# A change to a kernel

A Trainium2 kernel in raw Bass. Each change is traced through the code before it is run; then its result is given, and at the end why.

## The inputs

From the reference program:

~~~python
D_MODEL = 1024
BATCH = 1
SEQ = 256
DEPTH = 2
CHUNK = 64
MIX_WIDTH = D_MODEL
A_HEADS = 4
A_DK = 128
A_DV = 128
B_HEADS = 4
B_DK = 64
B_DV = 128
GLA_RANK = 16
GLA_TAU = 16.0
C_HEADS = 4
C_DK = 64
C_DV = 128
ROPE_BASE = 10000.0
D_WIDTH = 512
D_BLOCKS = 8
D_BLOCK_DIM = D_WIDTH // D_BLOCKS
D_CONV = 4
RGLRU_C = 8.0
MOE_GROUPS = 4
MOE_EXPERTS_PER_GROUP = 8
MOE_N_EXPERTS = MOE_GROUPS * MOE_EXPERTS_PER_GROUP
MOE_TOPK = 2
MOE_DFF = 512
N_EVEN = (DEPTH + 1) // 2
N_ODD = DEPTH // 2
EPS = 1e-6
EVEN_SPLITS = (A_HEADS * A_DK, A_HEADS * A_DK, A_HEADS * A_DV, A_HEADS * A_DV,
               B_HEADS * B_DK, B_HEADS * B_DK, B_HEADS * B_DV, GLA_RANK, B_HEADS * B_DV)
EVEN_IN = sum(EVEN_SPLITS)
ODD_SPLITS = (C_HEADS * C_DK, C_HEADS * C_DK, C_HEADS * C_DV, C_HEADS * C_DV, D_WIDTH, D_WIDTH)
ODD_IN = sum(ODD_SPLITS)
kernel_name = 'hybrid_hgrn2_gla_retnet_rglru_hmoe'
~~~

The reference program's inputs, by name, type and shape:

~~~text
x: float32 [1, 256, 1024]
norm_mix: float32 [2, 1024]
norm_ffn: float32 [2, 1024]
norm_final: float32 [1024]
even_w_in: float32 [1, 1024, 3600]
hgrn_lb_logits: float32 [3, 512]
hgrn_norm_w: float32 [1, 512]
gla_w_up: float32 [1, 16, 256]
gla_b_up: float32 [1, 256]
gla_norm_w: float32 [1, 512]
even_w_out: float32 [1, 1024, 1024]
odd_w_in: float32 [1, 1024, 2560]
ret_norm_w: float32 [1, 512]
conv_w: float32 [1, 4, 512]
conv_b: float32 [1, 512]
rglru_w_r: float32 [1, 8, 64, 64]
rglru_b_r: float32 [1, 512]
rglru_w_i: float32 [1, 8, 64, 64]
rglru_b_i: float32 [1, 512]
rglru_lambda: float32 [1, 512]
odd_w_out: float32 [1, 1024, 1024]
moe_w_group: float32 [2, 1024, 4]
moe_b_group: float32 [2, 4]
moe_w_expert: float32 [2, 1024, 32]
moe_b_expert: float32 [2, 32]
moe_w1: float32 [2, 32, 1024, 512]
moe_w3: float32 [2, 32, 1024, 512]
moe_w2: float32 [2, 32, 512, 1024]
~~~

## The kernel

This version passes the check below. Parts that the changes do not touch are left out, as marked.

~~~python
from contextlib import ExitStack
import numpy as np
import concourse.bass as bass
from concourse import mybir
F32 = mybir.dt.float32
F32R = mybir.dt.float32r
I32 = mybir.dt.int32
U8 = mybir.dt.uint8
BF16 = mybir.dt.bfloat16
ACT = mybir.ActivationFunctionType
ALU = mybir.AluOpType
AX = mybir.AxisListType
P = 128
# ... lines 14 to 55 left out
SHAPE_CONSTS = {"ident": 128, "ones": 128, "row_of": 128, "col_of": KC, "before": 128, "iota": 256, "down4": 4,
                "swap": 128, "rope": 1024, "decay": 1536}
KEPT = {"ident": 128, "ones": 128, "before": 128, "iota": 256, "down4": 4}
LENT = {"swap": 128, "rope": 1024, "decay": 1536, "w_rg": 1024, "row_of": 128, "col_of": KC}
# ... lines 60 to 62 left out
    at, out = 0, {}
# ... lines 64 to 67 left out
def shape_constants():
# ... lines 69 to 83 left out
    parts = {"ident": np.eye(P), "row_of": (p[:, None] % (P // KC) == p[None, :] // KC),
             "col_of": (p[:, None] // (P // KC) == np.arange(KC)[None, :]), "before": (p[:, None] < p[None, :]), "ones": np.ones((P, P)),
             "swap": (p[:, None] == (p[None, :] ^ half)), "rope": rope, "decay": decay.reshape(P, -1),
# ... lines 87 to 97 left out
def trunk(nc, x_in, even_w_in, even_w_out, odd_w_in, odd_w_out, gla_w_up, rglru_w_r, rglru_w_i,
# ... lines 99 to 104 left out
    with ExitStack() as ctx:
# ... lines 106 to 110 left out
        sums_of_x = ctx.enter_context(nc.psum_tensor("sums_of_x", [P, Q, 512], F32))
        bank = [low_banks[:, q, :] for q in range(Q)] + [sums_of_x[:, q, :] for q in range(Q)]
# ... lines 113 to 118 left out
        x_at = -(-nc.sbuf_base // 32) * 32
        x = sb("x", [P, TT, D])
        act_at = -(-nc.sbuf_base // 32) * 32
        act_T = sb("act_T", [P, KC, T])
        assert act_at - x_at == 4 * HALF
        y_at = -(-nc.sbuf_base // 32) * 32
        y_T = sb("y_T", [P, KC, T])
        consts = sb("consts", [P, n_kept])
        vecs = sb("vecs", [P, n_vec])
        masks = sb("masks", [P, len(LEVELS) * P], U8)
        tok = sb("tok", [P, TT, D])
        gates = sb("gates", [P, TT, D])
        sums = sb("sums", [P, 2])
        root = sb("root", [P, 2])
        scale = sb("scale", [P, 2])
        scale_2 = sb("scale_2", [P, 2])
        lb_e = sb("lb_e", [P, 3, 4])
        lb_t = sb("lb_t", [P, 3, 4])
        head_ss = sb("head_ss", [P, 16])
        head_r = sb("head_r", [P, 16])
        head_m = sb("head_m", [P, 8])
        lent_from = -(-nc.sbuf_base // 32) * 32
        lent = sb("lent", [P, PIECE])
        w_rg = lent[:, lent_at["w_rg"][0]:lent_at["w_rg"][0] + 1024].rearrange("p (g m c) -> p g m c", g=2, m=4)
        sp = sb("sp", [P, 8, 4])
        counts = sb("counts", [1, NE], I32)
        zeros = sb("zeros", [P, T], BF16)
        spare = sb("spare", [P, 4])
        w_cols = sb("w_cols", [P, 2 * KC])
        def const(name, a=0, b=None):
            at, w = (kept_at if name in KEPT else lent_at)[name]
            return (consts if name in KEPT else lent)[:, at + a:at + (w if b is None else b)]
        up_pairs = nc.alloc_sbuf_tensor_at("up_pairs", [P, (lent_from - weights_at) // 4 + PIECE], F32, offset=weights_at)
        lent_place = (lent_from - weights_at) // 4
        x_place = (x_at - weights_at) // 4
        def up_slot(e):
            return ORDER[(e - (e > FOURTH)) % 3]
        def w1_place(e):
            return x_place if e == FOURTH else up_slot(e) * SLOT
        def w3_place(e):
            return lent_place if e == FOURTH else up_slot(e) * SLOT + PIECE
        def at_place(at):
            return up_pairs[:, at:at + PIECE]
        def up_view(e):
            first = at_place(w1_place(e))
            return bass.AP(first.tensor, first.offset, [first.ap[0], [512, KC], [w3_place(e) - w1_place(e), 2], [1, 512]])
        final_w = y_T[:, KC // 2:, :].rearrange("p k t -> p (k t)")
        def vec(name, a=0, b=None):
            at, w = vec_at[name]
            return vecs[:, at + a:at + (w if b is None else b)]
        ident = const("ident")
        rests = {unit: nc.alloc_sbuf_tensor_at(f"w_lo{unit}", [P, PIECE], F32R, offset=weights_at + 4 * (UNITS[unit][0] * SLOT + UNITS[unit][1]))
                 for unit in range(len(UNITS))}
        act_lo = nc.alloc_sbuf_tensor_at("act_lo", [P, KC, T], F32R, offset=act_at)
        y_lo = nc.alloc_sbuf_tensor_at("y_lo", [P, KC, T], F32R, offset=y_at)
        w_hi = nc.alloc_sbuf_tensor_at("w_hi", [P, 2, HALF], F32R, offset=weights_at + 4 * PIECE)
        act_hi = nc.alloc_sbuf_tensor_at("act_hi", [P, KC, T], F32R, offset=weights_at + 4 * 2 * PIECE)
        y_hi = nc.alloc_sbuf_tensor_at("y_hi", [P, KC, T], F32R, offset=weights_at + 4 * (2 * PIECE + HALF))
        def work(at, size):
            return weights[:, 2, at:at + size]
        qA, kA, bA = (work(i * 1024, 1024) for i in range(3))
        decA = [work(3072 + i * 1024, 1024) for i in range(2)]
        qB, kB, bB = (work(5120 + i * 512, 512) for i in range(3))
        low, w_up = work(6656, T), work(6912, T)
        masks_wide = weights[:, 2, 7168:7168 + len(LEVELS) * P]
        SA = work(8192, 1536)
        SB = work(9728, 1536)
        decB = [work(11264 + i * 512, 512) for i in range(2)]
        def head_squares(grp, a):
            return work((4096, 8192)[grp] + 512 * a, 512)
        restart, restart_B = decA[1], decB[1]
        def buffer_of(l, i):
            return 2 if STEPS[l][i - 1][1] is None else (i - (l == 0 and i > last_step(0, "b_low"))) % 2
        def step_parts(l, i):
            name, unit, half = STEPS[l][i - 1]
# ... lines 194 to 200 stand in the diff
        o1 = 7168 + 4 * DXW
        SC = work(o1, 1536)
        squares_of_heads = work(o1 + 1536, 1024)
        dg, gl = (work(o1 + 1536 + i * 1024, 1024) for i in range(2))
        assert o1 + 1536 + 2 * 1024 <= SLOT
        x_T = x[:, :, :].rearrange("p a d -> p (a d)").rearrange("p (k t) -> p k t", k=KC)
        squares = gates[:, :, :].rearrange("p a d -> p (a d)").rearrange("p (k t) -> p k t", k=KC)
        sumsq, row = y_T[:, 0, :], y_T[:, 1, :]
        def pair_of(v, b):
            return v[:, 2 * b:2 * b + 2, :]
        def pair_in_bank(b):
            return bank[b][:, :].rearrange("p (k t) -> p k t", k=2)
        def first_piece(l, k):
            _, raw_w, lo, hi = step_parts(l, 1 + k // 4)
            part = slice(k % 4 * 512, k % 4 * 512 + 512)
            return raw_w[:, part], lo[:, part], hi[:, part]
        free = {"y_T": (y_T[:, :, :].rearrange("p k t -> p (k t)"), 0), "gates": (gates[:, :, :].rearrange("p a d -> p (a d)"), 0)}
        def over(host, *shape):
            flat, at = free[host]
            size = int(np.prod(shape))
            free[host] = (flat, at + size)
            assert at + size <= TT * D
            v = flat[:, at:at + size]
            names = "abcd"[:len(shape)]
            return v.rearrange(f"p ({' '.join(names)}) -> p {' '.join(names)}", **dict(zip(names[1:], shape[1:])))
        free["y_T"] = (free["y_T"][0][:, 0:KC // 2 * T], 0)
        r_small = over("y_T", 2, 8, 4)
        r_rows = over("y_T", TT, ROUTE + FILLERS)
        r_left = over("y_T", TT, NE + FILLERS)
        r_wide = over("y_T", 2, TT, NE)
        r_tops, r_pair = over("y_T", TT, 8), over("y_T", TT, 8)
        r_cols = over("y_T", TT, 8)
        chosen = over("y_T", TT, NE)
        gate = over("y_T", TT, NE)
        logits_T = over("y_T", T)
        place = over("y_T", TT, NE)
        pick = over("gates", TT, PASS)
        spread = over("gates", TT, P)
        spread_T = over("gates", TT * P)
        got = over("gates", T)
        got_T = over("gates", 2, Q, PASS)
        silu = over("gates", P)
        hid = over("gates", P)
        hid_T = over("gates", Q, PASS)
        y_tok = over("gates", T)
        ident_loaded, vecs_loaded, route_w_loaded, w_up_loaded = map(sem, ("ident_loaded", "vecs_loaded", "route_w_loaded", "w_up_loaded"))
        w_picked, w_turned, w_cols_set = map(sem, ("w_picked", "w_turned", "w_cols_set"))
        consts_loaded, rg_loaded, final_w_loaded = map(sem, ("consts_loaded", "rg_loaded", "final_w_loaded"))
        x_loaded = [sem(f"x_loaded{a}") for a in range(TT)]
        half_loaded, piece_loaded = {}, {}
        for even, odd, parts in (("a_f", "d_x", 3), ("a_q", None, 2), ("even_out1", "odd_out0", 2)):
            for half in range(parts):
                both = sem(f"loaded_{even}_{odd}_part{half}")
                half_loaded[even, half], half_loaded[odd, half] = (both, 0), (both, 16)
        for even, odd in (("b_qk", "d_gate"), ("a_i", "c_v"), ("b_v", "c_g"), ("a_g", "c_qk"), ("even_out0", "odd_out1")):
            both = sem(f"loaded_{even}_{odd}")
            piece_loaded[even], piece_loaded[odd] = (both, 0), (both, 16)
        for name in ("b_low", "b_r"):
            piece_loaded[name] = (sem(f"loaded_{name}"), 0)
        def is_loaded(load):
            return load[0], load[1] + 16
        hi_set, step_done = Staged(sem("hi_set"), len(STEPS[0])), Staged(sem("step_done"), len(STEPS[0]) - 1)
        lo_set = Staged(sem("lo_set"), len(STEPS[0]))
        first_hi, first_lo = Staged(sem("first_hi"), KC), Staged(sem("first_lo"), KC)
        def splits_of(l, i):
            return 3 if i == 3 else 2 if (l, i) == (0, last_step(0, "b_low") + 1) else 1
        def rest_is_set(l, i):
            return lo_set.at(l, i)
        up_loaded = [sem(f"up_loaded_slot{s}") for s in range(SLOTS)]
        down_loaded = [sem(f"down_loaded_slot{s}") for s in range(SLOTS)]
        masks_loaded = sem("masks_loaded")
        pool_set, vector_step, scalar_step = map(sem, ("pool_set", "vector_step", "scalar_step"))
        squared = Staged(sem("squared"), 4)
        mean_set = Staged(sem("mean_set"), 1)
        rooted = Staged(sem("rooted"), 1)
# ... lines 276 to 303 left out
        qk_kept, swapped, rotated = map(sem, ("qk_kept", "swapped", "rotated"))
# ... lines 305 to 392 left out
        def _(sp_q):
# ... lines 394 to 527 left out
            n_lent = const_at["swap"][0]
# ... lines 529 to 543 left out
            sp_q.dma_start(consts[:, 2 * P:], shape_consts[:, n_first:n_lent]).then_inc(consts_loaded, 16)
# ... lines 545 to 548 left out
            sp_q.wait_ge(*step_done.at(0, last_step(0, "b_qk")))
            load_down(0, 2, ORDER[2])
            fourth_w3(0)
            sp_q.wait_ge(*step_done.at(0, last_step(0, "a_i")))
            piece("b_r", 3, even_w_in, C["b_r"])
            sp_q.wait_ge(*step_done.at(0, last_step(0, "b_v")))
            out_weights("even_out0", 0, even_w_out, 0)
            sp_q.wait_ge(*step_done.at(0, last_step(0, "a_g")))
            early_up(0)
            sp_q.wait_ge(scores_ready_A, 3 + len(LEVELS))
            load_w(0, 0, moe_w1, w1_place(0), up_loaded[up_slot(0)])
            for half in range(2):
                sp_q.wait_ge(*step_done.at(0, last_step(0, "b_r") - 1 + half))
                out_half("even_out1", 3, even_w_out, 4, half)
                if half == 0:
                    sp_q.wait_ge(scores_ready_B, 2 * (len(LEVELS) + 2))
                    sp_q.wait_ge(*heads_mean.at(0, 1))
                    load_w(0, 0, moe_w3, w3_place(0), up_loaded[up_slot(0)])
            half_down(0, 1, 0, down_loaded[ORDER[1]])
            sp_q.wait_ge(*heads_mean.at(0, 2))
            first_experts(0)
            load_experts(0)
            C = ODD_COLS
            up_to(NE - 3)
            for e in (NE - 3, NE - 2):
                sp_q.wait_ge(up_loaded[up_slot(e)], up_count(0, e))
            sp_q.wait_ge(down_loaded[ORDER[(NE - 3) % 3]], down_count(0, NE - 3))
            sp_q.wait_ge(*fourth_up.at(0, 48))
            sp_q.wait_ge(up_done, up_to(NE - 2))
            piece("d_x", 0, odd_w_in, C["d_x"])
            piece("c_qk", 1, odd_w_in, C["c_qk"])
            piece("d_gate", 2, odd_w_in, C["d_gate"])
            sp_q.dma_start(lent[:, 0:lent_at["w_rg"][0]], shape_consts[:, n_lent:]).then_inc(consts_loaded, 16)
            piece("c_g", 3, odd_w_in, C["c_g"])
            up_to(NE - 1)
            sp_q.wait_ge(*step_done.at(1, last_step(1, "d_x")))
            piece("c_v", 0, odd_w_in, C["c_v"])
            sp_q.wait_ge(*step_done.at(1, last_step(1, "c_qk")))
            early_up(1)
            sp_q.wait_ge(*step_done.at(1, last_step(1, "d_gate")))
            load_down(1, 2, ORDER[2])
            sp_q.wait_ge(ret_ready, 4)
            load_w(1, 0, moe_w1, w1_place(0), up_loaded[up_slot(0)])
            sp_q.wait_ge(*step_done.at(1, last_step(1, "c_v")))
            out_weights("odd_out1", 0, odd_w_out, 4)
            sp_q.wait_ge(ret_kept, 4)
            fourth_w3(1)
            for half in range(2):
                sp_q.wait_ge(*step_done.at(1, last_step(1, "c_g") - 1 + half))
                out_half("odd_out0", 3, odd_w_out, 0, half)
                if half == 0:
                    sp_q.wait_ge(*y_rest.at(1, 4))
                    load_w(1, 0, moe_w3, w3_place(0), up_loaded[up_slot(0)])
            half_down(1, 1, 0, down_loaded[ORDER[1]])
            sp_q.wait_ge(*heads_mean.at(1, 1))
            first_experts(1)
            load_experts(1)
            sp_q.wait_ge(final_set_v, 1)
            sp_q.dma_start(out[0, P:2 * P, :], tok[:, 1, :]).then_inc(out_stored, 16)
        @block.gpsimd
        def _(pool):
            pool.memset(w_up, 0.0).then_inc(pool_set, 1)
            pool.memset(zeros[:, :], 0.0).then_inc(pool_set, 1)
            pool.memset(restart, 1.0).then_inc(pool_set, 1)
            pool.wait_ge(pool_set, 3)
            pool.memset(restart.rearrange("p (n t) -> p n t", t=P)[:, :, 0:1], 0.0).then_inc(pool_set, 1)
            pool.memset(restart_B, 1.0).then_inc(pool_set, 1)
            pool.wait_ge(pool_set, 5)
            pool.memset(restart_B.rearrange("p (n t) -> p n t", t=P)[:, :, 0:1], 0.0).then_inc(pool_set, 1)
            pool.wait_ge(masks_loaded, 16)
            pool.tensor_copy(masks[:, :], masks_wide).then_inc(pool_set, 1)
            pool.wait_ge(*raw_kept.at(1, 1))
            pool.memset(w_rg[:, :, :, :], 0.0).then_inc(pool_set, 1)
            pool.wait_ge(pool_set, 8)
            for g, w in enumerate((rglru_w_r, rglru_w_i)):
# ... lines 624 to 629 stand in the diff
                pe.wait_ge(w_picked, 2)
                for l in range(2):
                    ins = pe.matmul(bank[0][:, KC * l:KC * (l + 1)], sumsq[:, 0:P] if l == 0 else sumsq[:, P:2 * P], const("col_of"),
                                    start=True, stop=True)
                ins.then_inc(w_turned, 1)
            def turn_tokens():
                for a in range(TT):
                    if a:
                        turn_norm_weights()
                    pe.wait_ge(x_loaded[a], 16)
                    for k in range(KC):
                        ins = pe.transpose(chunk_in_bank(k)[:, a * P:(a + 1) * P], x[:, a, k * P:(k + 1) * P], ident)
                        if a and k % 2:
                            ins.then_inc(turned, 1)
            def three(dst, a_hi, a_lo, b_hi, b_lo, start, stop, shared=False):
                pe.matmul(dst, a_hi, b_hi, start=start, stop=False, skip_group_check=shared)
                pe.matmul(dst, a_hi, b_lo, start=False, stop=False, skip_group_check=shared)
                return pe.matmul(dst, a_lo, b_hi, start=False, stop=stop, skip_group_check=shared)
            def first_channels(l):
                for k in range(KC):
                    _, lo, hi = first_piece(l, k)
                    pe.wait_ge(*first_lo.at(l, k + 1))
                    pe.wait_ge(act_rest, KC * l + k + 1)
                    for m in range(4):
                        cols = slice(m * P, (m + 1) * P)
                        ins = three(bank[m][:, 0:T], hi[:, cols], lo[:, cols], act_hi[:, k, :], act_lo[:, k, :],
                                    k == 0, k == KC - 1)
                    if k % 4 == 3:
                        ins.then_inc(step_done.sem, 1)
            def by_channel(l, i, banks, midway=None):
                _, _, lo, hi = step_parts(l, i)
                half = STEPS[l][i - 1][2]
                pe.wait_ge(*rest_is_set(l, i))
                for m, b in enumerate(banks):
                    if midway:
                        midway(m)
                    for j in range(4):
                        k, cols = half * 4 + j, slice(j * 512 + m * P, j * 512 + m * P + P)
                        ins = three(bank[b][:, 0:T], hi[:, cols], lo[:, cols], act_hi[:, k, :], act_lo[:, k, :],
                                    k == 0, k == KC - 1)
                ins.then_inc(step_done.sem, 1)
            def low_rank():
                w = work(LOW_AT, KC * P).rearrange("p (k c) -> p k c", k=KC)[:, :, 0:LOW]
                pe.wait_ge(*is_loaded(piece_loaded["b_low"]))
                for half in range(2):
                    for part in (act_hi, act_lo):
                        for j in range(Q):
                            k = half * Q + j
                            ins = pe.matmul(bank[0][LOW * j:LOW * (j + 1), 0:T], w[:, k, :], part[:, k, :].bitcast(F32),
                                            start=(half == 0 and part is act_hi), stop=(half == 1 and part is act_lo),
                                            tile_position=(0, LOW * j), skip_group_check=True)
                ins.then_inc(step_done.sem, 1)
            def by_token(l, i, banks, midway=None):
                _, _, lo, hi = step_parts(l, i)
                half = STEPS[l][i - 1][2]
                pe.wait_ge(*rest_is_set(l, i))
                for a, b in enumerate(banks):
                    if midway and a:
                        midway()
                    for j in range(4):
                        k, cols, rows = half * 4 + j, slice(j * 512, (j + 1) * 512), slice(a * P, (a + 1) * P)
                        ins = three(bank[b][:, :], act_hi[:, k, rows], act_lo[:, k, rows], hi[:, cols], lo[:, cols],
                                    k == 0, k == KC - 1)
                ins.then_inc(step_done.sem, 1)
            def turn_y(l, first, at_bank):
                for b in range(2):
                    for j in range(2):
                        k = first + 2 * b + j
                        for a in range(TT):
                            at = j * T + a * P
                            ins = pe.transpose(bank[at_bank + b][:, at:at + P], gates[:, a, k * P:(k + 1) * P], ident)
                    ins.then_inc(y_turned.sem, 1)
            def norms_of_tokens(s, b):
                pe.wait_ge(*squares_added.at(s - 1, 1))
                for a in range(TT):
                    ins = pe.matmul(bank[b][:, a:a + 1], squares[:, 0, a * P:(a + 1) * P], const("ones", 0, 1), start=True, stop=True)
# ... lines 706 to 776 left out
            def even_mixer():
# ... lines 778 to 780 left out
                pe.matmul(bank[ROW_BANK][:, T:2 * T], const("ones"), sumsq, start=True, stop=True).then_inc(row_ready.sem, 1)
# ... lines 782 to 847 left out
                                if cross:
                                    query = queries[rows, m, P:2 * P]
                                elif i:
                                    query, size = second_halves(query, LEVELS[i - 1]), 64
                                at = (a * 2 + m) * size
                                ins = pe.matmul(bank[(1, 3)[parity] if i % 2 else 6 + parity][:, at:at + size], key, query,
                                                start=True, stop=True)
                                if a == tiles[-1] and m == 1:
                                    ins.then_inc(scores_ready_B, 1)
                scores_A(0)
                by_channel(0, 7, range(4, 8))
                scores_A(1)
                for i in range(2, len(LEVELS) + 2):
                    project(6 + i)
                    scores_A(i)
                    scores_B(i - LAG)
                scores_B(len(LEVELS) + 1 - LAG + 1)
                SAv = SA.rearrange("p (b h t) -> p b h t", b=3, h=HEADS)
                SBv = SB.rearrange("p (q b m t) -> p q b m t", q=2, b=3, m=2)
                def heads(grp):
                    for a in range(TT):
                        for h in range(HEADS):
                            blocks = [(0, 0)] if a == 0 else [(2, 0), (1, 1)]
                            for j, (b, src) in enumerate(blocks):
                                S = SAv[:, b, h, :] if grp == 0 else SBv[:, h % 2, b, h // 2, :]
                                v = tok[:, src, grp * 512 + h * P:grp * 512 + (h + 1) * P]
                                ins = pe.matmul(bank[2 * a + grp][:, h * P:(h + 1) * P], S, v,
                                                start=(j == 0), stop=(j == len(blocks) - 1))
                        ins.then_inc(heads_ready.sem, 1)
                pe.wait_ge(scores_kept_A, 2 + len(LEVELS))
                pe.wait_ge(cross_kept_A, 1)
                pe.wait_ge(*proj_kept.at(0, 2))
                heads(0)
                project(15, lambda: scores_B(len(LEVELS) + 1))
                pe.wait_ge(*y_ready.at(0, 8))
                pe.wait_ge(cross_kept_B, 2)
                turn_y(0, 0, 6)
                pe.wait_ge(scores_kept_B, 2 * (len(LEVELS) + 1))
                pe.wait_ge(*proj_kept.at(0, 4))
                heads(1)
                def turn_second():
                    pe.wait_ge(*y_ready.at(0, 16))
                    turn_y(0, 4, 6)
                pe.wait_ge(*y_rest.at(0, 2))
                project_out(0, 16, first=True, midway=lambda: pe.wait_ge(*proj_kept.at(0, 8)))
                pe.wait_ge(*y_rest.at(0, 4))
                project_out(0, 17, midway=turn_second)
                pe.wait_ge(*y_rest.at(0, 6))
                project_out(0, 18)
                pe.wait_ge(*y_rest.at(0, 8))
                finish_out(0, 19)
            def odd_mixer():
                keep_warm(6, 0)
                first_channels(1)
                pe.wait_ge(*raw_kept.at(1, 4))
                def norms_midway(m):
                    if m == 2:
                        pe.wait_ge(dx_kept, 4)
                        norms_of_tokens(2, 0)
                def row_midway(m):
                    if m == 1:
                        pe.wait_ge(*row_scaled.at(1, 2))
                        pe.matmul(bank[1][:, 0:T], const("ones"), sumsq, start=True, stop=True).then_inc(row_ready.sem, 1)
                by_channel(1, 3, range(4, 8), norms_midway)
                by_channel(1, 4, range(4, 8), row_midway)
                def open_gates(pair):
                    pe.wait_ge(conv_done, 2 * pair + 2)
                    for g in range(2):
                        for j in range(2):
                            m = 2 * pair + j
                            ins = pe.matmul(bank[2 * g + pair][:, j * T:(j + 1) * T], w_rg[:, g, m, :],
                                            xc[:, m * T:(m + 1) * T], start=True, stop=True)
                        ins.then_inc(rg_ready, 1)
                def gates_read(m):
                    if m == 2:
                        pe.wait_ge(rg_gated, 6)
# ... lines 924 to 933 stand in the diff
                rotv = rot.rearrange("p (z m t) -> p z m t", z=2, m=2)
                pe.wait_ge(rg_gated, 8)
                pe.wait_ge(rotated, 1)
                for b, (s0, t0) in enumerate(((0, 0), (P, P), (0, P))):
                    for m in range(2):
                        for parity in range(2):
                            rows = slice(64 * parity, 64 * parity + 64)
                            at = (b % 2 * 2 + m) * P
                            ins = pe.matmul(bank[(4 if b == 2 else 2) + parity][:, at:at + P], rotv[rows, 1, m, s0:s0 + P],
                                            rotv[rows, 0, m, t0:t0 + P], start=True, stop=True)
                            if b and m == 1:
                                ins.then_inc(ret_ready, 1)
                pe.wait_ge(dg_kept, 4)
                for i in (7, 8):
                    by_token(1, i, (6, 7))
                by_token(1, 9, (0, 1))
                SCv = SC.rearrange("p (q b m t) -> p q b m t", q=2, b=3, m=2)
                pe.wait_ge(ret_kept, 4)
                pe.wait_ge(*proj_kept.at(1, 2))
                for a in range(TT):
                    for h in range(HEADS):
                        blocks = [(0, 0)] if a == 0 else [(2, 0), (1, 1)]
                        for j, (b, src) in enumerate(blocks):
                            ins = pe.matmul(bank[2 + a][:, h * P:(h + 1) * P], SCv[:, h % 2, b, h // 2, :],
                                            tok[:, src, h * P:(h + 1) * P], start=(j == 0), stop=(j == len(blocks) - 1))
                    ins.then_inc(heads_ready.sem, 1)
                by_token(1, 10, (0, 1))
                pe.wait_ge(*y_rest.at(1, 4))
                project_out(1, 11, first=True)
                def turn_retention():
                    pe.wait_ge(*y_ready.at(1, 8))
                    pe.wait_ge(*proj_kept.at(1, 4))
                    turn_y(1, 0, 0)
                project_out(1, 12, midway=turn_retention)
                pe.wait_ge(*y_rest.at(1, 8))
                project_out(1, 13)
                finish_out(1, 14)
            def route(l):
                def begin_sums(b):
                    for k in (2 * (b - X_BANK), 2 * (b - X_BANK) + 1):
                        ins = pe.matmul(chunk_in_bank(k), ident, act_T[:, k, :], start=(k % 2 == 0), stop=True, skip_group_check=True)
                    return ins
                if l == 0:
                    begin_sums(5)
                    pe.wait_ge(*mean_set.at(1, 1))
                    begin_sums(4)
                pe.wait_ge(*chosen_set.at(l, 1))
                pe.wait_ge(consts_loaded, 16)
                pe.matmul(bank[0][:, 0:NE], const("before"), chosen[:, 0, :], start=True, stop=True)
                pe.matmul(bank[0][:, NE:2 * NE], const("before"), chosen[:, 1, :], start=True, stop=False)
                pe.matmul(bank[0][:, NE:2 * NE], const("ones"), chosen[:, 0, :], start=False, stop=True)
                pe.matmul(bank[0][:, 64:64 + NE], const("ones"), chosen[:, 0, :], start=True, stop=False)
                pe.matmul(bank[0][:, 64:64 + NE], const("ones"), chosen[:, 1, :], start=False, stop=True).then_inc(ranks_ready.sem, 1)
                if l == 0:
                    pe.wait_ge(*x_kept.at(0, 2))
                    begin_sums(6)
                    begin_sums(7).then_inc(sums_begun, 1)
            def experts(l):
                def start():
                    if l == 1:
                        pe.wait_ge(*mean_set.at(3, 1))
                        keep_warm(4, 2)
                    pe.wait_ge(*x_kept.at(l, 4))
                    pe.wait_ge(*routed.at(l, 2))
                def expert(e, like, turn, passes):
                    last, slot = like == NE - 1, ORDER[like % 3]
                    up = up_view(like)
                    down = weights[:, slot, 2 * PIECE:].rearrange("p (c d) -> p c d", c=Q)
                    all_up, all_down = up_count(l, like) + 32 * turn, down_count(l, like) + 16 * turn
                    def body(base, n, read_tokens):
                        pe.wait_ge(picked, 2 * n + 2)
                        for a in range(TT):
                            for q in range(Q):
                                ins = pe.matmul(bank[0][PASS * q:PASS * (q + 1), 0:T], pick[:, a, :], tok[:, a, q * T:(q + 1) * T],
                                                start=(a == 0), stop=(a == TT - 1), tile_position=(0, PASS * q), skip_group_check=True)
# ... lines 1009 to 1076 left out
        def _(act):
# ... lines 1078 to 1221 left out
            def odd_mixer():
# ... lines 1223 to 1232 left out
                for m in range(4):
                    act.copy(raw[:, m * T:(m + 1) * T], bank[4 + m][:, 0:T]).then_inc(qk_kept, 1)
# ... lines 1235 to 1352 left out
        def _(dve):
            steps = [0]
            def mark(ins):
                steps[0] += 1
                ins.then_inc(vector_step, 1)
            def link(ins):
                mark(ins)
# ... lines 1360 to 1379 left out
            def norm_columns():
                dve.wait_ge(ident_loaded, 32)
                dve.wait_ge(vecs_loaded, 16)
                for l in range(2):
                    w = vec("norm_mix", KC * l, KC * (l + 1))
                    tt(sumsq[:, l * P:(l + 1) * P].rearrange("p (h n) -> p h n", n=KC),
                       const("row_of").rearrange("p (h n) -> p h n", n=KC), w.unsqueeze(1).to_broadcast([P, P // KC, KC]),
# ... lines 1387 to 1430 left out
            def finish_mix(l):
# ... lines 1432 to 1443 left out
                mark(tt(squares[:, 7, :], act_T[:, 7, :], act_T[:, 7, :], ALU.mult))
# ... lines 1445 to 1485 left out
            def even_mixer():
# ... lines 1487 to 1601 left out
                gap_B(7)
                keep_B(5)
                decay_B(7)
                gap_B(8)
                keep_B(6)
                decay_B(8)
                keep_B(7)
                def mean_heads(grp):
                    for a in range(TT):
                        b = 2 * a + grp
                        dve.wait_ge(*heads_squared.at(0, 2 * grp + a + 1))
                        mark(dve.tensor_reduce(head_ss[:, 4 * b:4 * b + 4],
                                               head_squares(grp, a).rearrange("p (h c) -> p h c", h=HEADS), AX.X, ALU.add))
                    dve.wait_ge(vector_step, steps[0])
                    part = by_group(head_ss, grp)
                    ts(part, part, 1.0 / P, EPS, ALU.mult, ALU.add).then_inc(heads_mean.sem, 1)
                def norm_heads(grp):
                    dve.wait_ge(*heads_root.at(0, grp + 1))
                    part = by_group(head_r, grp)
                    link(dve.reciprocal(part, part))
                    for a in range(TT):
                        b = 2 * a + grp
                        if grp:
                            dve.wait_ge(*proj_kept.at(0, 7 + a))
                        for h in range(HEADS):
                            y = gates[:, a, grp * 512 + h * P:grp * 512 + (h + 1) * P]
                            stt(y, bank[b][:, h * P:(h + 1) * P], head_r[:, 4 * b + h:4 * b + h + 1], y,
                                ALU.mult, ALU.mult).then_inc(y_ready.sem, 1)
                mean_heads(0)
                dve.wait_ge(gates_open, 1)
                norm_heads(0)
                rest_step(0, 16)
                y_scale(0, 0, 6, vec("even_w"))
                mean_heads(1)
                rest_step(0, 17)
                norm_heads(1)
                rest_step(0, 18)
                y_scale(0, 2, 6, vec("even_w"))
                rest_step(0, 19)
                finish_mix(0)
            def odd_mixer():
                add_squares(2, 1)
                rest_step(1, 3)
                mark(dve.memset(dx[:, :, 0:3], 0.0))
                add_squares(2, 2)
                add_squares(2, 3)
                add_chunk(1).then_inc(squares_added.sem, 1)
                rest_step(1, 4)
                tokens_mean(2, 0)
                token_scale(1)
                dve.wait_ge(*row_ready.at(1, 1))
                link(dve.tensor_copy(row, bank[1][:, 0:T]))
                dve.wait_ge(dx_kept, 4)
                for pair in range(2):
                    both = slice(2 * pair, 2 * pair + 2)
                    link(tt(dx[:, both, 3:3 + T], dx[:, both, 3:3 + T], row.unsqueeze(1).to_broadcast([P, 2, T]), ALU.mult))
                    for j in range(CONV):
                        for n in range(2):
                            m = 2 * pair + n
                            o = xc[:, m * T:(m + 1) * T]
                            w = vec("conv_w", 4 * j + m, 4 * j + m + 1)
                            if j == 0:
                                mark(ts(o, dx[:, m, 0:T], w, vec("conv_b", m, m + 1), ALU.mult, ALU.add))
                            else:
                                dve.wait_ge(vector_step, steps[0] - (1 if j < CONV - 1 else 1 - n))
                                ins = stt(o, dx[:, m, j:j + T], w, o, ALU.mult, ALU.add)
                                if j < CONV - 1:
                                    mark(ins)
                                else:
                                    ins.then_inc(conv_done, 1)
                tt(scale_2[:, :], scale[:, :], scale[:, :], ALU.mult).then_inc(scale_2_set, 1)
                rest_step(1, 5)
                tables = const("rope").rearrange("p (w z t) -> p w z t", w=2, z=2)
                dve.wait_ge(consts_loaded, 32)
                dve.wait_ge(qk_kept, 4)
# ... lines 1677 to 1685 stand in the diff
                dve.wait_ge(rg_gated, 8)
                dve.wait_ge(conv_done, 4)
                link(tt(xc, xc, ii, ALU.mult))
                rest_step(1, 7)
                dve.wait_ge(a_done, 4)
                dve.wait_ge(th_root, 1)
                link(stt(th, rr, 1.0, th, ALU.add, ALU.mult))
                link(tt(xc, xc, th, ALU.mult))
                for m in range(4):
                    part = slice(m * T, (m + 1) * T)
                    mark(dve.tensor_tensor_scan(ii[:, part], rr[:, part], xc[:, part], 0.0, ALU.mult, ALU.add))
                dve.wait_ge(dg_kept, 4)
                dgm = dg.rearrange("p (m t) -> p m t", m=4)
                tt(dgm, dgm, row.unsqueeze(1).to_broadcast([P, 4, T]), ALU.mult).then_inc(dg_scaled, 1)
                rest_step(1, 8)
                decay = const("decay").rearrange("p (q c) -> p q c", q=2)
                SCq = SC.rearrange("p (q c) -> p q c", q=2)
                for j, (q, a, b, bk) in enumerate(((0, 0, 512, 2), (1, 0, 512, 3), (0, 512, 768, 4), (1, 512, 768, 5))):
                    dve.wait_ge(ret_ready, j + 1)
                    tt(SCq[:, q, a:b], bank[bk][:, 0:b - a], decay[:, q, a:b], ALU.mult).then_inc(ret_kept, 1)
                dve.wait_ge(dg_squared, 1)
                dve.wait_ge(dg_scaled, 1)
                stt(gl, gl, 1.0, dg, ALU.add, ALU.mult).then_inc(dg_inner, 1)
                rest_step(1, 9)
                dve.wait_ge(dg_tanh, 1)
                link(stt(gl, gl, 1.0, dg, ALU.add, ALU.mult))
                link(stt(dg, ii, 0.5, gl, ALU.mult, ALU.mult))
                dgv = dg.rearrange("p (k t) -> p k t", k=4)
                link(dve.tensor_copy(y_hi[:, 4:8, :], dgv))
                for k in range(4):
                    tt(y_lo[:, 4 + k, :], dgv[:, k, :], y_hi[:, 4 + k, :].bitcast(F32), ALU.subtract).then_inc(y_rest.sem, 1)
                rest_step(1, 10)
                for a in range(TT):
                    dve.wait_ge(*heads_ready.at(1, a + 1))
                    hv = bank[2 + a][:, :].rearrange("p (h c) -> p h c", h=HEADS)
                    mean = head_m[:, 4 * a:4 * a + 4]
                    link(dve.tensor_reduce(mean, hv, AX.X, ALU.add))
                    link(ts(mean, mean, 1.0 / P, scale[:, a:a + 1], ALU.mult, ALU.mult))
                    stt(gates[:, a, 512:1024].rearrange("p (h c) -> p h c", h=HEADS), hv, scale[:, a:a + 1],
                        mean.unsqueeze(2).to_broadcast([P, HEADS, P]), ALU.mult, ALU.subtract).then_inc(centred, 1)
                rest_step(1, 11)
                for a in range(TT):
                    dve.wait_ge(*heads_squared.at(1, a + 1))
                    mark(dve.tensor_reduce(head_ss[:, 4 * a:4 * a + 4],
                                           squares_of_heads[:, a * 512:(a + 1) * 512].rearrange("p (h c) -> p h c", h=HEADS), AX.X, ALU.add))
                dve.wait_ge(vector_step, steps[0])
                ts(head_ss[:, 0:8], head_ss[:, 0:8], 1.0 / P, EPS, ALU.mult, ALU.add).then_inc(heads_mean.sem, 1)
                dve.wait_ge(*heads_root.at(1, 1))
                link(dve.reciprocal(head_r[:, 0:8], head_r[:, 0:8]))
                rest_step(1, 12)
                for a in range(TT):
                    dve.wait_ge(*proj_kept.at(1, 3 + a))
                    for h in range(HEADS):
                        y = gates[:, a, h * P:(h + 1) * P]
                        stt(y, gates[:, a, 512 + h * P:512 + (h + 1) * P], head_r[:, 4 * a + h:4 * a + h + 1], y,
                            ALU.mult, ALU.mult).then_inc(y_ready.sem, 1)
                rest_step(1, 13)
                y_scale(1, 0, 0, vec("ret_w"))
                rest_step(1, 14)
                finish_mix(1)
            def route(l):
                marks, gap, e4, others = (r_small[:, :, j, :] for j in range(4))
                g, lm, row = r_rows[:, :, 0:NG], r_rows[:, :, NG:ROUTE], r_rows[:, :, NG:]
                below, e32 = r_wide[:, 0], r_wide[:, 1]
                top_g, top_mark, sum_g, total = (r_cols[:, :, j:j + 1] for j in range(4))
                mark(dve.memset(r_rows[:, :, ROUTE:], FILLER))
                mark(dve.memset(r_pair[:, :, :], FILLER))
                dve.wait_ge(*logits_turned.at(l, 1))
                dve.wait_ge(*scale_set.at(l, 1))
                dve.wait_ge(consts_loaded, 16)
                for a in range(TT):
                    stt(r_rows[:, a, 0:ROUTE], bank[ROUTE_BANKS[l][1]][:, a * 64:a * 64 + ROUTE], scale[:, a:a + 1],
                        vec("b_route", l * ROUTE, (l + 1) * ROUTE), ALU.mult, ALU.add).then_inc(rows_kept.sem, 1)
                dve.wait_ge(vector_step, steps[0])
                dve.wait_ge(*rows_kept.at(l, 2))
                link(dve.tensor_reduce(top_g, g, AX.X, ALU.max))
                for a in range(TT):
                    mark(stt(marks[:, a], g[:, a], top_g[:, a], const("down4"), ALU.is_equal, ALU.mult))
# ... lines 1764 to 1766 left out
                for a in range(TT):
                    v = lm[:, a].rearrange("p (g e) -> p g e", g=NG)
                    mark(stt(v, others[:, a].unsqueeze(2).to_broadcast([P, NG, NE_G]), -BIG1, v, ALU.mult, ALU.add))
                dve.wait_ge(vector_step, steps[0])
                for a in range(TT):
                    mark(dve.max(r_tops[:, a, :], lm[:, a, :]))
# ... lines 1773 to 1775 left out
                for a in range(TT):
                    mark(dve.match_replace(r_left[:, a, :], r_pair[:, a, :], row[:, a, :], TAKEN))
# ... lines 1778 to 1781 left out
                mark(dve.tensor_reduce(sum_g, e4, AX.X, ALU.add))
# ... lines 1783 to 1793 left out
            def experts(l, w):
                def expert(e, like, turn, passes):
                    def body(base, n, read_tokens):
                        numbers = const("iota")[:, bass.ds(base.with_bounds(max_val=T - PASS), PASS)]
# ... lines 1798 to 1884 left out
~~~

## The check

Each version is built for the chip and then run in the instruction-level simulator with its race detector on. The run must end, and the outputs must be finite and agree with the reference within bounds. A version can fail by a data race, a semaphore race, a deadlock, NaN or inf, wrong values, a read of memory that it has not written, or a refusal by the build. The simulator fills memory that was never written with NaN and refuses most reads of bytes that still belong to an earlier tile.

## Change 1, to the kernel above

~~~diff
--- before.py
+++ after.py
@@ -194,7 +194,7 @@
             slot, at = UNITS[unit]
             part = slice(half * HALF, (half + 1) * HALF)
             return name, weights[:, slot, at + part.start:at + part.stop], rests[unit][:, part], w_hi[:, buffer_of(l, i), :]
-        raw, rot, tmp = (work(i * 1024, 1024) for i in range(3))
+        raw, rot, tmp, turned_raw = (work(i * 1024, 1024) for i in range(4))
         xc, rr, ii, th = (work(4096 + i * 1024, 1024) for i in range(4))
         DXW = T + 4
         dx = work(7168, 4 * DXW).rearrange("p (m t) -> p m t", m=4)
@@ -624,6 +624,9 @@
                 for half in range(2):
                     pool.dma_start(w_rg[64 * half:64 * half + 64, g, :, 64 * half:64 * half + 64],
                                    w[0, half:8:2].rearrange("m d e -> d m e")).then_inc(rg_loaded, 16)
+            pool.wait_ge(qk_kept, 4)
+            for at in range(0, P, 32):
+                pool.dma_start(turned_raw[at ^ 32:(at ^ 32) + 32, :], raw[at:at + 32, :]).then_inc(swapped, 16)
         @block.tensor
         def _(pe):
             def turn_norm_weights():
@@ -924,10 +927,6 @@
                 pe.wait_ge(rg_loaded, 64)
                 open_gates(0)
                 pe.wait_ge(qk_kept, 4)
-                pe.wait_ge(consts_loaded, 32)
-                for j in range(2):
-                    pe.matmul(bank[4 + j][:, :], const("swap"), raw[:, j * 512:(j + 1) * 512],
-                              start=True, stop=True).then_inc(swapped, 1)
                 open_gates(1)
                 by_channel(1, 5, (6, 7, 0, 1), gates_read)
                 by_channel(1, 6, (6, 7, 0, 1))
@@ -1677,9 +1676,9 @@
                 tmpv, rawv, rotv = (z.rearrange("p (z m t) -> p z m t", z=2, m=2) for z in (tmp, raw, rot))
                 mark(tt(tmpv, rawv, tables[:, 0].unsqueeze(2).to_broadcast([P, 2, 2, T]), ALU.mult))
                 rest_step(1, 6)
-                dve.wait_ge(swapped, 2)
+                dve.wait_ge(swapped, 64)
                 for z in range(2):
-                    mark(tt(rotv[:, z], bank[4 + z][:, :].rearrange("p (m t) -> p m t", m=2),
+                    mark(tt(rotv[:, z], turned_raw[:, z * 512:(z + 1) * 512].rearrange("p (m t) -> p m t", m=2),
                             tables[:, 1, z:z + 1].to_broadcast([P, 2, T]), ALU.mult))
                 dve.wait_ge(vector_step, steps[0])
                 tt(rot, rot, tmp, ALU.add).then_inc(rotated, 1)
~~~

### Trace

1. The diff, hunk by hunk.
 - Hunk 1 adds `turned_raw`, the fourth of `work(i * 1024, 1024)`, which is `weights[:, 2, 3072:4096]`.
 - Hunk 2 ends the gpsimd block with a wait on `qk_kept` and four DMAs `raw` to `turned_raw`, each adding 16 to `swapped`.
 - Hunk 3 removes from PE `wait_ge(consts_loaded, 32)` and two matmuls into banks 4 and 5 that added 1 each to `swapped`.
 - Hunk 4 makes VectorE wait for `swapped` at 64 and read `turned_raw[:, z*512:(z+1)*512]` in place of `bank[4 + z]`.

2. The extent of the new buffer. raw is 0..1024, rot 1024..2048, tmp 2048..3072 and turned_raw 3072..4096. The next name is `xc` at 4096, then rr 5120, ii 6144, th 7168 minus its start at 7168-1024... the starts need care: `work(4096 + i * 1024, 1024)` for i = 0..3 gives xc 4096, rr 5120, ii 6144, th 7168.

3. That last start meets `dx = work(7168, 4 * DXW)`, so th and dx share bytes already in the passing code; th is used after the convolution. Neither touches 3072..4096. `SC`, `dg`, `gl` and `squares_of_heads` begin at o1 = 7168 + 4*260 = 8208 or above. No printed odd-mixer name lies in 3072..4096. Nothing is allocated anew, so space does not grow.

4. Who used 3072..4096 before? In layer 0 it is `decA[0]`, then expert weights. `x` holds TT*D = 2048 floats and the assert gives `act_at - x_at == 4 * HALF`, so HALF is 2048, and PIECE is two halves, 4096. A w1 load into slot 2 therefore covers 0..4096, the whole of raw, rot, tmp and turned_raw. Could the Pool DMA overwrite a w1 that PE still reads?
 - Pool does `pool.wait_ge(qk_kept, 4)`, fed by `act.copy(raw[...], bank[4 + m][:, 0:T]).then_inc(qk_kept, 1)`.
 - Those copies read the q/k projections that PE makes in `by_channel(1, 4, ...)`, after the layer 0 experts. The Trainium skill, on the TensorEngine, states that matmuls start and complete in program order, so the expert matmuls are finished. The expert loads were complete before PE read them.
 - `raw` itself lies in the same w1 piece. The ACT wait before the copies is in lines left out, but the copies cannot take correct values from banks 4..7 without PE's completed step. The region is free at the new write.

5. The next write over the buffer. SP does `sp_q.wait_ge(ret_ready, 4)` and then `load_w(1, 0, moe_w1, w1_place(0), ...)`, up to 4096 floats from the slot's start. If that slot is 2, it covers raw and turned_raw. The chain is: four DMAs finish, `swapped` is 64, VectorE reads turned_raw, both products are marked, `dve.wait_ge(vector_step, steps[0])`, `rotated` becomes 1, PE passes `wait_ge(rotated, 1)`, and the last of the two b = 1 and two b = 2 increments brings ret_ready to 4. Both the DMA reads of raw and the VectorE reads of turned_raw precede the load. Closed by `tt(rot, rot, tmp, ALU.add).then_inc(rotated, 1)` after the waits. `early_up(1)` follows the c_qk step; its destination is in lines left out. If it landed in 0..4096 of slot 2 it would already destroy live raw.

6. The loop by hand. `range(0, P, 32)`:
 - at = 0: at ^ 32 = 32, `turned_raw[32:64] <- raw[0:32]`.
 - at = 32: 0, `turned_raw[0:32] <- raw[32:64]`.
 - at = 64: 96, `turned_raw[96:128] <- raw[64:96]`.
 - at = 96: 64, `turned_raw[64:96] <- raw[96:128]`.
 Precedence: `(at ^ 32) + 32` is bracketed, and `at ^ 32` as the slice start stands alone. All 128 partitions are written once, 1024 columns each, so no NaN is left and destinations are disjoint.

7. Is this the same permutation? A matmul gives lhsT.T @ rhs, so out[m] = sum over p of swap[p, m]*raw[p]. With `p[:, None] == (p[None, :] ^ half)` that is raw[m ^ half]. `half` is set in a line left out. C_DK is 64 and two heads sit on a tile (`rows = slice(64 * parity, ...)`), so rotary halves are 32 partitions apart and half = 32 is what the layout requires. The DMA gives turned_raw[m] = raw[m ^ 32]. Values match, as plain fp32 moves.

8. Semaphore count. 4 DMAs x 16 = 64, and the wait is for 64. Four in flight share one semaphore; is that a partial-count hazard? The Trainium skill's DMA page warns that an intermediate value does not say which bytes landed. Here the only printed wait is for the full sum, which needs every increment of every DMA. PE's two increments are gone, so `swapped` has one kind of incrementer and starts at zero. The old threshold 2 does not remain in a printed line.

9. Source readiness. `m in range(4)` writes raw[:, m*256:(m+1)*256], each with an increment on the copy itself; four make all 1024 columns. Pool waits for 4. While the DMAs read raw, VectorE also only reads it: `mark(tt(tmpv, rawv, ...))`, output in 2048..3072. `rot` at 1024..2048 is separate. These two reads of `raw`, in SBUF, need no order between them.

10. DMA legality. Both sides are SBUF F32 with partitions from dim 0, 32 rows of contiguous 4096 bytes, no cast, no transpose. GpSimd may issue it. Neither side is PSUM. Descriptor counts are tiny.

11. Removed PE wait on consts_loaded. Which PE operands needed it? `swap`, in the lent part, which only the removed matmuls read in the printed code. `ones` and `before` are kept constants, from earlier loads; w_rg has `pe.wait_ge(rg_loaded, 64)`. VectorE still has `dve.wait_ge(consts_loaded, 32)` before rope and decay. The later `fourth_w3(1)` overwrite of lent waits for `ret_kept, 4`, after that VectorE wait, so the constants' DMA has finished.

12. Banks 4 and 5 without the swap matmuls. Their q/k contents are read by ACT, and PE keeps `pe.wait_ge(qk_kept, 4)`. Then `by_channel(1, 5, (6, 7, 0, 1), gates_read)` uses 6, 7, 0, 1, safe for 6 and 7 through that same wait. The b = 2 score matmuls write bank 4 + parity after `rotated`, each with start=True. No reader of banks 4 and 5 is left in between.

13. VectorE operands. `turned_raw[:, z*512:(z+1)*512]` rearranges to [P, 2, 256], the shape of rotv[:, z] and the broadcast table. raw is laid out (z m t), so z picks the former bank. All inputs begin at partition 0, so no different-quadrant case. Two SBUF inputs may hold up GpSimd on the shared port, a delay only.

14. Cycle check. Pool's new wait needs ACT, ACT needs PE steps 3 and 4, and those need VectorE rest steps issued before the swapped wait. The preceding Pool work is w_rg, whose `rg_loaded` PE needs earlier; nothing printed in Pool follows the new DMAs. VectorE's wait at 64 needs Pool and ACT, and through ACT the PE steps 3 and 4. PE step 6 uses `rest_step(1, 6)`, issued before it, and PE needs `rotated` only after that. No cycle.

15. Weighing. The riskiest access is the DMA write of turned_raw over the old slot 2 weight piece. It is closed on the front by `pool.wait_ge(qk_kept, 4)` and at the back by `dve.wait_ge(swapped, 64)` leading to `rotated` and `ret_ready`. Residual doubt lies in left-out lines, such as `half` and ACT's odd mixer. The forecast is a pass.

Verdict before the run: it passes the check (chance of passing: 90 in 100).

### Result

The version passed the check. It also gave the right result on a Trainium2 chip.

## Why change 1 passed

A near version failed with a data race:

~~~text
PsumBankConflict: PSUM bank conflict (core 0): PE WRITE(sums_of_x) and the earlier Activation READ(sums_of_x) both use PSUM bank 6, partitions 0-31, and nothing orders them: the earlier instruction is Activation instruction #279 and engine PE is only synchronized with Activation instructions through #276.
Prior Instruction I-4937 : ACT TensorCopy out=[dt.float32@weights_set+25088:[[36864, 128], [1, 256]]] in=[dt.float32@sums_of_x_set+1024:[[2048, 128], [1, 256]]]  update:S[qk_kept]++1
[cut]
~~~

From that version to this one:

~~~diff
--- before.py
+++ after.py
@@ -927,4 +927,5 @@
                 pe.wait_ge(rg_loaded, 64)
                 open_gates(0)
+                pe.wait_ge(qk_kept, 4)
                 open_gates(1)
                 by_channel(1, 5, (6, 7, 0, 1), gates_read)
~~~

The place that could most easily have broken is on PE, where the swap matmuls were removed. ACT copies the q/k projections out of banks 4 to 7 with `act.copy(raw[...], bank[4 + m][:, 0:T]).then_inc(qk_kept, 1)`. Soon after, `by_channel(1, 5, (6, 7, 0, 1), gates_read)` writes banks 6 and 7. `gates_read` waits only at m == 2, after both are written.

The removed matmuls read `raw`, but the wait before them, `pe.wait_ge(qk_kept, 4)`, also frees the banks. Change 1 keeps it.

The near version lacks that line. Its message names the pair: a PE WRITE of bank 6 and ACT I-4937, whose input offset 1024 is bank 6 and whose output 25088 is 512 floats into slot 2, so m = 2. PE was synchronized with ACT only through #276, before #279. The printed hunk adds exactly the missing wait.

The rule is in the message: one bank, partitions 0-31, nothing ordering the two. The Trainium skill's PSUM page says the same, by bank and quadrant.

The new DMA path also holds: `pool.wait_ge(qk_kept, 4)` in front, four increments of 16 met by `dve.wait_ge(swapped, 64)` behind, and banks 4 and 5 next written after `rotated`.

The trace in hindsight. The forecast was right. Step 12 decided it: it keeps `pe.wait_ge(qk_kept, 4)` as the guard of banks 6 and 7, though step 15 ranked the DMA write of `turned_raw` as riskier. Recounted: slot 2 columns 3072 to 4096, o1 = 8208, 4 x 16 = 64, and four `ret_ready` increments. 

Step 7 took `half` = 32 from the layout, as its line is left out. Step 4 inferred ACT's wait before the copies, and step 5 left the place of `early_up(1)` open. `UNITS`, also left out, was not checked against 3072 to 4096. The pass, with the right result on a chip too, settles these for the run version.

To carry over. When PE work that read an SBUF copy of PSUM data is removed, check whether the wait before it also keeps later matmuls from writing the banks that the copy reads, and keep it if so.
